# A change to a kernel

A Trainium2 kernel in raw Bass. Each change is traced through the code before it is run; then its result is given, and at the end why.

## The inputs

From the reference program:

~~~python
D_MODEL = 1024
BATCH = 1
SEQ = 512
DEPTH = 1
HEAD_DIM = 64
MIX_WIDTH = D_MODEL
ATTN_WIDTH = MIX_WIDTH // 2
ATTN_Q_HEADS = ATTN_WIDTH // HEAD_DIM
ATTN_KV_HEADS = 2
KV_WIDTH = ATTN_KV_HEADS * HEAD_DIM
WINDOW = 128
ATTN_BLOCK = 128
RWKV_WIDTH = MIX_WIDTH // 4
RWKV_HEADS = RWKV_WIDTH // HEAD_DIM
DECAY_LORA = 64
ICLR_LORA = 64
RWKV_LN_EPS = 64e-5
GLA_VAL_WIDTH = MIX_WIDTH // 4
GLA_HEADS = 4
GLA_VAL_DIM = GLA_VAL_WIDTH // GLA_HEADS
GLA_KEY_WIDTH = GLA_VAL_WIDTH // 2
GLA_KEY_DIM = GLA_KEY_WIDTH // GLA_HEADS
GLA_GATE_LORA = 16
GLA_GATE_NORMALIZER = 16.0
GLA_CHUNK = 64
IN_SPLITS = (ATTN_WIDTH, KV_WIDTH, KV_WIDTH, ATTN_WIDTH,
             3 * RWKV_WIDTH, RWKV_WIDTH,
             GLA_KEY_WIDTH, GLA_KEY_WIDTH, GLA_VAL_WIDTH, GLA_VAL_WIDTH)
IN_WIDTH = 2 * ATTN_WIDTH + 2 * KV_WIDTH + 4 * RWKV_WIDTH + 2 * GLA_KEY_WIDTH + 2 * GLA_VAL_WIDTH
NORM_EPS = 1e-6
DEPTH_2 = 2
N_META = 16
BLOCK_Q = 128
ROPE_THETA = 10000.0
RMS_EPS = 1e-6
def setup_inputs(seed=0):
    out = dict(first_inputs(seed))
    for name, value in second_inputs(seed + 1).items():
        if name != "x":
            out[name + "_2"] = value
    return out
def setup_inputs(seed=0):
    import zlib
    import numpy as np
    out = dict(_drawn_inputs(seed))
    spreads = {}
    factors = {'attn_sinks': 4.357,
     'rwkv_mu_w': 8.0,
     'rwkv_a0': 4.001,
     'rwkv_k_k': 5.165,
     'rwkv_k_a': 2.887,
     'rwkv_ln_w': 3.394,
     'rwkv_ln_b': 4.687,
     'gla_gk_b': 3.448,
     'gla_norm_w': 3.373,
     'da_lambda_q1_2': 8.0,
     'da_subln_2': 3.265,
     'dsa_norm_2': 4.327,
     'dsa_idx_k_norm_2': 5.623,
     'ffn_norm_2': 2.877,
     'ffn_conv_b_2': 2.923}
    for name, (base, spread) in spreads.items():
        noise = np.random.default_rng([zlib.crc32(name.encode()), seed]).standard_normal(out[name].shape)
        drawn = base * np.exp(spread * noise) if base else spread * noise
        out[name] = __import__('jax').numpy.asarray(drawn.astype(out[name].dtype))
    for name, factor in factors.items():
        out[name] = (out[name] * factor).astype(out[name].dtype)
    return out
~~~

## The kernel

This version passes the check below. Parts that the changes do not touch are left out, as marked.

~~~python
import math
from contextlib import ExitStack
import numpy as np
from concourse import mybir
P = 128
D = 1024
KT = D // P
T1 = 512
META = 16
T2 = T1 + META
HALF = T2 // 2
KEEP = META - 4
TK = T2 - KEEP
HALF_K = TK // 2
FFN = 2816
# ... lines 16 to 22 stand in the diff
    ("ada_b", 24), ("norm_pre", 8), ("norm_post", 8), ("mu_rkv", 6), ("mu_w", 8), ("mu_a", 8),
    ("w0", 2), ("a0", 2), ("k_k", 2), ("k_a", 2), ("r_k", 2), ("ln_w", 2), ("ln_b", 2), ("gk_b", 1),
# ... lines 25 to 33 left out
N_ADA = 16
N_GATE = 8
N_IN1 = 26
N_OUT = 8
# ... lines 38 to 40 left out
N_DOWN = 3 * KT
S_IN1 = N_ADA
S_SPLIT = S_IN1 + 1
RING1 = RING // 2
S_OUT1 = S_IN1 + N_IN1
S_DA = S_OUT1 + N_OUT
# ... lines 47 to 53 left out
N_SLOTS = S_DOWN1 + N_DOWN
def build(nc, ins, out_t):
# ... lines 56 to 62 left out
    def sb(name, shape, dt=F32):
        return ctx.enter_context(nc.sbuf_tensor(name, shape, dt))
    def sem(name):
        return ctx.enter_context(nc.semaphore(name))
    class Steps:
        def __init__(self, eng, counter):
            self.eng, self.counter, self.n = eng, counter, 0
        def did(self, ins):
            ins.then_inc(self.counter, 1)
# ... lines 72 to 96 left out
    first = ExitStack()
    ARENA = 31040
    arena = first.enter_context(nc.sbuf_tensor("arena", [P, ARENA], F32))
    ring = first.enter_context(nc.sbuf_tensor("ring", [P, RING, KT * P], F32))
    hn_raw = first.enter_context(nc.sbuf_tensor("hn_raw", [P, KT * (T2 + 1)], F32))
# ... lines 102 to 107 stand in the diff
        def take(self, *dims):
            n = int(np.prod(dims))
            v = self.base[:, self.at:self.at + n]
            self.at += n
            assert self.at <= self.size, (self.at, self.size)
            names = "abcd"[:len(dims)]
            if len(dims) == 1:
                return v
            return v.rearrange("p (" + " ".join(names) + ") -> p " + " ".join(names), **dict(zip(names[:-1], dims[:-1])))
# ... lines 117 to 119 left out
    c1 = Carve(arena, ARENA)
# ... lines 121 to 138 left out
    gz = c1.take(T1)
    low = c1.take(T1)
    glow = c1.take(T1)
# ... lines 142 to 150 left out
    loraW = c1.take(KT, P)
# ... lines 152 to 154 left out
    gate_w = c1.take(D)
    h1_tail_at = c1.at
    c1.take(4, T1)
    cg = Carve(arena[:, att_at:ARENA], ARENA - att_at)
    g_b = norm_tmp[:, 0:T1]
    g_d = cg.take(2, T1)
    g_ql = cg.take(2, T1 // 2)
    g_sq = cg.take(2, T1)
    g_cols = cg.take(16)
    g_kl = cg.take(2, T1)
    g_vt = cg.take(4, 256)
# ... lines 166 to 172 stand in the diff
    g_kd = ch.take(T1)
    g_o = ch.take(2, T1)
    cr = Carve(arena[:, front:ARENA], ARENA - front)
# ... lines 176 to 206 left out
    lvlmask = first.enter_context(nc.sbuf_tensor("lvlmask", [P, 6, 64], F32))
    glamask = first.enter_context(nc.sbuf_tensor("glamask", [P, 7, T1 // 2], U8))
    diagmask = first.enter_context(nc.sbuf_tensor("diagmask", [P, P], U8))
    gblock = first.enter_context(nc.sbuf_tensor("gblock", [P, 256], F32))
    reset64 = first.enter_context(nc.sbuf_tensor("reset64", [P, T1], F32))
    reset128 = first.enter_context(nc.sbuf_tensor("reset128", [P, T1], F32))
    first.close()
    rounded = ExitStack()
    class Overlay:
        def __init__(self):
            self.at = 0
        def take(self, name, at, dims):
            if at > self.at:
                rounded.enter_context(nc.sbuf_tensor("ahead_of_" + name, [P, at - self.at], F32))
            self.at = at + int(np.prod(dims))
            return rounded.enter_context(nc.sbuf_tensor(name, [P, *dims], F32R))
    over = Overlay()
# ... lines 224 to 230 stand in the diff
    w_hi = sb("w_hi", [P, W_RING, KT * P], F32R)
    w_lo = sb("w_lo", [P, W_RING, KT * P], F32R)
# ... lines 233 to 237 left out
    arena2 = second.enter_context(nc.sbuf_tensor("arena2", [P, ARENA2], F32))
# ... lines 239 to 276 left out
    heads_out.enter_context(nc.sbuf_tensor("ahead_of_o_lo", [P, 2 * T2], F32))
    o_lo = heads_out.enter_context(nc.sbuf_tensor("o_lo", [P, KT, T2], F32R))
    heads_out.enter_context(nc.sbuf_tensor("ahead_of_o_hi", [P, ARENA2 - 8 * 2 * T2 - 10 * T2], F32))
    o_hi = heads_out.enter_context(nc.sbuf_tensor("o_hi", [P, KT, T2], F32R))
    heads_out.close()
    third = ExitStack()
    third.enter_context(nc.sbuf_tensor("tables_again", [P, 2 * T2], F32))
# ... lines 284 to 296 left out
    w_loaded = [sem(f"w_loaded{r}") for r in range(RING)]
    hi_loaded = [sem(f"hi_loaded{r}") for r in range(W_RING)]
    lo_summed = [sem(f"lo_summed{r}") for r in range(W_RING)]
    names = """once_dve once_pe once_act r_sums r_pointwise r_inputs r_norm_pe r_norm_dve r_norm_act slot_used params_in x_in consts_in meta_in out_stored dve_step act_step
        c_in c_silu x_in_2 cond_in ada_copied ada_cols lora_in gate_in gate_used norm_sq norm_sum norm_var norm_std hn_ready shift_diff lora_scaled
        lora_done in1_evac zeroed zero_cols
        s1_scores s1_soft s1_exp s1_prob s1_trans s1_pt s1_pv s1_out v1_trans v1_tok
        g_absz g_ln g_cum g_diff tables_in g_exp g_lvl g_score g_taken g_zero g_tr g_trc g_qk g_sc g_sd g_ops g_ost g_osq g_osum g_ovar g_done
                   r_prod r_masked r_tokps r_toksb
        r_n0 r_nready r_tps r_tsb r_xps x_upd r_wps r_wsb r_wtsb r_mps r_ups r_usb r_kps r_sps r_ssb r_dps r_dsb r_yps r_ysb
# ... lines 307 to 313 stand in the diff
    block = ctx.enter_context(nc.Block())
    def bank(b, n=T1):
# ... lines 316 to 339 left out
    def ring_slot(n):
        return ring[:, n % (RING if n < S_IN1 else RING1), :]
    def ring_loaded(n):
        if n < S_IN1:
# ... lines 344 to 352 stand in the diff
        return psum[:, 4 * i + b, :]
# ... lines 354 to 358 left out
        return rmask[:, 256:320].rearrange("p (a m) -> p a m", a=1).to_broadcast([P, n, 64])
# ... lines 360 to 368 stand in the diff
    def g_half(v, lv, late):
# ... lines 370 to 381 left out
    IDX_AT = {9: (0, 4), 10: (4, 8), 11: (8, 10), 12: (10, 12), 13: (12, 14), 14: (14, 16)}
    def idx_step(g, k):
        if g not in IDX_AT:
            return None
        first, end = IDX_AT[g]
# ... lines 387 to 398 left out
    DA_UNITS = [(hd, n) for hd in range(8) for n in range(4)]
# ... lines 400 to 406 left out
    def unit_cols(hd):
        first = DA_UNITS.index((hd, 0))
        return slice(first, first + 4)
# ... lines 410 to 415 left out
        return len(DA_ITEMS) + v + 1 + sum(x <= v for x in LAST_AT)
# ... lines 417 to 426 stand in the diff
    END = (slice(META, META + T1 // 2), slice(META + T1 // 2, T2))
# ... lines 428 to 435 left out
    def tensor_block2(pe):
        mm = nc.tensor.matmul
        def slot(n):
            r, count = w_turn(n)
            pe.wait_ge(lo_summed[r], count)
            return [w.rearrange("p (k m) -> p k m", k=KT) for w in split_at(n)]
# ... lines 442 to 444 left out
        def both(g, w, x, j, k, first, last, parts=ALL):
# ... lines 446 to 451 left out
        def norm_sum(v, parts=ALL):
            pe.wait_ge(S["sq_used"], (KT - 1) * (v - 1))
# ... lines 454 to 456 left out
        def project(s0, groups, v, free, after=None, parts=ALL, between=None):
            for g in groups:
                w = slot(s0 + g)
                free(g)
                for k in range(KT):
                    if g == 0:
                        pe.wait_ge(S["hn_ready"], hn_base(v) + k + 1)
                    last = both(g, w, (hn_hi, hn_lo), k, k, k == 0, k == KT - 1, parts)
                    if k == KT - 1:
                        last.then_inc(S["slot_used"], 1)
# ... lines 467 to 697 left out
        residual(S_DAO, 0, da_o_free, first=2)
# ... lines 699 to 758 left out
        def last_sum(a):
            pe.wait_ge(S["sq_used"], (KT - 1) * 5 + a)
# ... lines 761 to 763 left out
        for a in range(2):
            o = psum[:, 2 * ((KT - 1) % 3) + a, 0:T1 // 2]
            for k in range(FT):
                if a == 0 and k % 8 == 0:
                    w.append(slot(N_SLOTS - 3 + k // 8))
# ... lines 769 to 771 left out
                if a == 1 and k == 3:
# ... lines 773 to 800 stand in the diff
            if n == S_DSA + 6:
                pool.wait_ge(S["norm_var"], 5)
# ... lines 803 to 817 stand in the diff
        if n < S_DA + W_RING:
            act.wait_ge(S["slot_used"], S_DA)
        nc.scalar.activation(split_at(n)[1], split_at(n)[0].bitcast(F32), ACT.Copy, scale=-1.0).then_inc(S["w_negated"], 1)
    def act_block2(act):
# ... lines 822 to 827 left out
        act.dma_start(cosT, ins["cosT"]).then_inc(S["rope_in"], 16)
        act.dma_start(sinT, ins["sinT"]).then_inc(S["rope_in"], 16)
        def ahead(n):
            weight_high(act, n + W_RING - 1)
        def norm_tile(v, k, gain):
            t = tokens(v)
            if v < 6:
                A(hn_hi[:, k, t], h[:, k, t], ACT.Identity, scale=gain(k)).then_inc(S["x_hi"], 1)
            if k >= 3:
                act.wait_ge(S["sq_used"], (KT - 1) * (v - 2) + k - 2)
# ... lines 838 to 854 left out
        def to_tokens(j):
            act.wait_ge(S["v_tr"], 8 + j + 1)
            A(vtok[:, 0:4, j * P:(j + 1) * P], psum[:, 6, :].rearrange("p (n m) -> p n m", n=4), ACT.Copy)
            A(vtok[0:16, 4, j * P:(j + 1) * P], psum[0:16, 7, 0:P], ACT.Copy).then_inc(S["v_tok"], 1)
# ... lines 859 to 984 left out
        act.dma_start(cosT, ins["cosT"]).then_inc(S["rope_in"], 16)
        act.dma_start(sinT, ins["sinT"]).then_inc(S["rope_in"], 16)
# ... lines 987 to 989 left out
        act.wait_ge(S["slot_used"], S_DSA + 1)
# ... lines 991 to 995 left out
        for g in range(2, N_DSA):
            ahead(S_DSA + g)
            for u in range(*IDX_AT.get(g + 1, (0, 0))):
                act.wait_ge(S["i_sc"], u + 1)
                for c in range(2):
                    if u >= 2:
                        act.wait_ge(S["i_acc"], 2 * (u - 2) + c + 1)
                    A(idx_relu(u, c), idx_bank(u, c), ACT.Relu, scale=0.125).then_inc(S["i_relu"], 1)
# ... lines 1004 to 1015 left out
        for k in range(KT - 1):
            A(h[:, k, META:T2], h[:, k, META:T2], ACT.Identity, scale=col("final_norm", k)).then_inc(S["x_hi"], 1)
        act.wait_ge(S["sq_used"], (KT - 1) * 4 + KT - 3)
        for a in range(2):
            act.wait_ge(S["res_done"], 24 + KT + a)
            A(square(6, KT - 1)[:, END[a]], h[:, KT - 1, END[a]], ACT.Square).then_inc(S["norm_sq"], 1)
            if a == 0:
                act.wait_ge(S["norm_var"], 7)
# ... lines 1024 to 1032 stand in the diff
            t = tokens(v)
            if v < 6:
                ve.wait_ge(S["x_hi"], KT * v + k + 1)
                V.scalar_tensor_tensor(out=hn_lo[:, k, t], in0=h[:, k, t], scalar=gain(k), in1=hn_hi[:, k, t].bitcast(F32),
                                       op0=ALU.mult, op1=ALU.subtract).then_inc(S["hn_ready"], 1)
            if k:
                ve.wait_ge(S["norm_sq"], KT * v + k + 1)
                if k > 1:
                    ve.wait_ge(S["sq_used"], (KT - 1) * (v - 2) + k - 1)
                V.tensor_tensor(square_sum(v)[:, t], square_sum(v)[:, t], square(v, k)[:, t], ALU.add).then_inc(S["sq_used"], 1)
        def norm_scale(v):
# ... lines 1044 to 1047 left out
            elif v == 5:
# ... lines 1049 to 1061 left out
        def rope(i, s0, g):
            ve.wait_ge(S["slot_used"], s0 + g + 2)
# ... lines 1064 to 1094 left out
        def da_attention():
# ... lines 1096 to 1132 left out
            def variance(a, b, items):
                ve.wait_ge(S["hd_sum"], items)
                first = esum[:, 2 * a:2 * b:2]
# ... lines 1136 to 1140 left out
            def scale(hd):
# ... lines 1142 to 1147 left out
            def low(j):
# ... lines 1149 to 1180 left out
        def dsa_attention():
            def soft(v):
# ... lines 1183 to 1186 left out
                if p is None:
                    V.tensor_tensor_reduce(out=halves(dsa_prob(v, 0)), in0=psum[:, 2 * (v % 2):2 * (v % 2) + 2, 0:HALF], in1=halves(sel[:, 3, :]),
                                           scale=-0.125, scalar=BIG, op0=ALU.add, op1=ALU.min, accum_out=stat[:, v % 4, 0:1]).then_inc(S["a_max"], 2)
# ... lines 1190 to 1270 left out
                    V.tensor_tensor(c, u_c[:, (g - 1) % 4, t], c, ALU.mult).then_inc(S["prod_done"], 1)
# ... lines 1272 to 1389 left out
        def last_residual(a):
            ve.wait_ge(S["slot_used"], N_SLOTS - 2 + a)
            V.tensor_tensor(h[:, last, END[a]], h[:, last, END[a]], psum[:, 2 * (last % 3) + a, 0:T1 // 2], ALU.add).then_inc(S["res_done"], 1)
        def last_squares(a):
            ve.wait_ge(S["norm_sq"], KT * 7 + a)
            ve.wait_ge(S["sq_used"], last * 4 + last - 1)
            V.tensor_tensor(square_sum(6)[:, END[a]], square_sum(6)[:, END[a]], square(6, last)[:, END[a]], ALU.add).then_inc(S["sq_used"], 1)
# ... lines 1397 to 1399 left out
        def last_inverse(a):
            ve.wait_ge(S["norm_std"], 7 + a)
            V.reciprocal(rs[:, END[a]], rs[:, END[a]]).then_inc(S["final_done"], 1)
        def final(a, tiles):
            ve.wait_ge(S["final_done"], a * (KT + 1) + 1)
            for k in tiles:
                if k < KT - 1:
                    ve.wait_ge(S["x_hi"], KT * 6 + k + 1)
                    V.tensor_tensor(h[:, k, END[a]], h[:, k, END[a]], rs[:, END[a]], ALU.mult).then_inc(S["final_done"], 1)
                else:
                    V.scalar_tensor_tensor(out=h[:, k, END[a]], in0=h[:, k, END[a]], scalar=col("final_norm", k), in1=rs[:, END[a]],
                                           op0=ALU.mult, op1=ALU.mult).then_inc(S["final_done"], 1)
# ... lines 1412 to 1422 left out
    def _(sp):
        sp.dma_start(c_col, ins["c_col"]).then_inc(S["c_in"], 16)
        for k, half in ((0, "x_in"), (4, "x_in_2")):
            sp.dma_start(h[:, k:k + 4, META:T2], ins["xT"][:, k:k + 4, :]).then_inc(S[half], 16)
        for r in range(RING):
# ... lines 1428 to 1464 stand in the diff
                m = 4 * ((i - 8) % 2 if i < 10 else (i - 10) % 4) + r
                dst = (qi_sb if i < 10 else qs if i < 14 else kz)[:, m // 2, :]
                for half, src in enumerate((rope_t(i, 0), rope_t(i, 3))):
                    at = 64 * (m % 2) + 32 * half
                    sp.dma_start(dst[at:at + 32], src[32 * r:32 * r + 32, :]).then_inc(scattered[i % 2], 16)
        for i in range(8, 18):
            dsa_scatter(i)
        def store(a, k, end):
            sp.wait_ge(S["final_done"], (KT + 1) * a + 1 + end)
            sp.dma_start(out_t[:, k:end, END[a].start - META:END[a].stop - META], h[:, k:end, END[a]]).then_inc(S["out_stored"], 16)
# ... lines 1475 to 1477 left out
        sp.wait_ge(S["out_stored"], 16 * 6)
    @block.tensor
    def _(pe):
        mm = nc.tensor.matmul
        def slot(n):
# ... lines 1483 to 1489 stand in the diff
            mm(out, w[0][:, k, :], x_lo, start=False, stop=False)
            return mm(out, w[1][:, k, :], x_hi, start=False, stop=stop)
# ... lines 1492 to 1504 left out
        for q in range(4):
            for m in range(4 * q, 4 * q + 4):
                pe.wait_ge(w_loaded[m % RING], 16 * (m // RING + 1))
# ... lines 1508 to 1511 left out
            last.then_inc(S["slot_used"], 4)
# ... lines 1513 to 1522 left out
        def in1(item, g, between=None):
            w = split_slot(S_IN1 + g)
            free_bank(item)
            for k in range(KT):
                if g == 1:
                    pe.wait_ge(S["hn_ready"], KT + k + 1)
                last = three(in_bank(item), w, k, h1_hi(k), h1_lo(k), k == 0, k == KT - 1)
                if k == KT - 1:
                    last.then_inc(S["slot_used"], 1)
# ... lines 1532 to 1673 left out
        for lv in range(1, 8):
# ... lines 1675 to 1753 left out
        for lv in range(6):
# ... lines 1755 to 1825 left out
        for g in range(N_OUT):
            w = split_slot(S_OUT1 + g)
            for j, k in enumerate(MIX_ORDER):
                if g == 0:
                    pe.wait_ge(S["hn_ready"], 2 * KT + j + 1)
                last = three(bank(OUT_BANKS[g]), w, k, mix_hi(k), mix_lo(k), j == 0, j == KT - 1)
            last.then_inc(S["slot_used"], 1)
        pe.wait_ge(S["y_sum"], KT - 1)
# ... lines 1834 to 1836 left out
    def _(pool):
        g = nc.gpsimd
        g.memset(zb[:, :, 0:1], 0.0).then_inc(S["zeroed"], 1)
        def g_distance(lv):
            n = T1 // (2 << lv)
            e, b = g_e(lv), g_b.rearrange("p (n w) -> p n w", w=2 << lv)
# ... lines 1843 to 1860 stand in the diff
                    pool.wait_ge(S["r_masked"], 4 * i + 4)
                else:
                    pool.wait_ge(S["r_tps"], 2 * (lv - 2) + i + 1)
                    if lv == 2:
# ... lines 1865 to 1870 stand in the diff
        A = nc.scalar.activation
# ... lines 1872 to 1881 left out
        for q in range(4):
            act.wait_ge(S["slot_used"], 4 * q + 4)
            A(ada_row[:, q, :], psum[:, 2 + q, :], ACT.Copy).then_inc(S["ada_copied"], 1)
# ... lines 1885 to 1892 stand in the diff
            elif item == 0:
                act.wait_ge(S["lora_done"], 1)
            elif item < 13:
                act.wait_ge(S["lora_done"], 2 + item - 8)
            else:
                act.wait_ge(S["slot_used"], S_IN1 + item - 5 + 1)
            return in_bank(item)
        def evac(dst, item, func=ACT.Copy, part=slice(0, P), **kw):
# ... lines 1901 to 1907 stand in the diff
        evac(low[64:P, :], 0, part=slice(64, P)).then_inc(done, 1)
        ahead(1)
        take(1)
        evac(glow, 1).then_inc(done, 1)
# ... lines 1912 to 1928 left out
        evac(gz, 12, ACT.Identity, bias=col("gk_b")).then_inc(done, 1)
# ... lines 1930 to 1938 left out
        A(v1tok, psum[:, 7, 0:512].rearrange("p (a b) -> p a b", a=4), ACT.Copy).then_inc(S["v1_tok"], 1)
# ... lines 1940 to 1948 left out
        def s1_copy(u):
# ... lines 1950 to 1952 left out
            if u >= 2:
                act.wait_ge(S["s1_pv"], u - 1)
            A(pt1[:, u % 2, 0:w], psum[:, 6, 0:w], ACT.Copy).then_inc(S["s1_pt"], 1)
        LATE = ([(zb[:, j, 1:T1 + 1], 1.0) for j in range(6)] + [(gq, 32.0 ** -0.5), (gk, 1.0)] + [(gv[:, j, :], 1.0) for j in range(2)]
                + [(rgate[:, j, :], 1.0) for j in range(2)] + [(ggate[:, j, :], 1.0) for j in range(2)])
        def late(j):
# ... lines 1959 to 1961 left out
            evac(dst, ALONE + j, scale=f).then_inc(done, 1)
        def g_power(lv):
            act.wait_ge(S["g_diff"], lv + 1)
            A(g_e(lv), g_e(lv), ACT.Exp, scale=1.0 / 16).then_inc(S["g_exp"], 1)
# ... lines 1966 to 1969 left out
        for u in range(16):
            while 8 * taken + 7 <= 7 * u + 6 and taken < 14:
                late(taken)
                taken += 1
# ... lines 1974 to 1981 stand in the diff
        act.wait_ge(S["g_cum"], 2)
        A(g_d[:, 1, :], g_d[:, 1, :], ACT.Exp, scale=1.0 / 16).then_inc(S["g_exp"], 1)
        A(g_d[:, 0, :], g_b, ACT.Exp, scale=1.0 / 16).then_inc(S["g_exp"], 1)
        for j in range(2):
            act.wait_ge(S["g_tr"], j + 1)
# ... lines 1987 to 1994 stand in the diff
        for i in range(2):
            last = A(r_sq[:, i, :], zk[:, i, :], ACT.Square, scale=col("k_k", i))
        last.then_inc(S["r_pointwise"], 1)
        A(r_dec, sg, ACT.Copy, scale=-math.exp(-0.5)).then_inc(S["r_pointwise"], 1)
        act.wait_ge(S["r_inputs"], 1)
        A(r_e[:, E_DOWN], r_b, ACT.Exp, scale=-1.0)
        A(r_e[:, E_UP], r_b, ACT.Exp).then_inc(S["r_pointwise"], 1)
        for i in range(2):
            last = A(r_bon[:, i, :], asig[:, i, :], ACT.Identity, scale=col("k_a", i), bias=small[:, 40 + i:41 + i])
# ... lines 2004 to 2010 left out
        for c in range(4):
            act.wait_ge(S["g_ops"], c + 1)
            A(g_o[:, 0:2, c * P:(c + 1) * P], psum[:, c % 2, 0:2 * P].rearrange("p (j t) -> p j t", j=2), ACT.Copy).then_inc(S["g_ost"], 1)
# ... lines 2014 to 2019 left out
        def r_tokens(k):
            act.wait_ge(S["r_tokps"], k + 1)
            m = 2 * TURNS[k]
            A(r_tok[:, m:m + 2, :, :], psum[:, 4 * (k % 2) + 3, :].rearrange("p (u q m) -> p u q m", u=2, q=4), ACT.Copy).then_inc(S["r_toksb"], 1)
        def r_copy(dst, i, b, **kw):
            return A(items(dst, i), r_bank(i, b).rearrange("p (u m) -> p u m", u=8), ACT.Copy, **kw)
        for lv in range(6):
# ... lines 2027 to 2035 left out
        for i in range(2):
            act.wait_ge(S["r_wps"], 2 + 2 * i + 2)
            r_copy(r_wt, i, 1, scale=-1.0).then_inc(S["r_wsb"], 1)
            act.wait_ge(S["r_ups"], i + 1)
            r_copy(r_ub, i, 3).then_inc(S["r_usb"], 1)
        def out_high(k):
            A(mix_hi(k), mix[:, k, :], ACT.Copy).then_inc(S["x_hi"], 1)
        for i in range(2):
            act.wait_ge(S["r_yps"], i + 1)
            A(sg[:, i, :], r_bank(i, 2), ACT.Copy).then_inc(S["r_ysb"], 1)
        act.wait_ge(S["s1_out"], 16)
# ... lines 2047 to 2059 left out
        for i in range(2):
            act.wait_ge(S["r_done"], i + 1)
# ... lines 2062 to 2069 stand in the diff
        A(y1(N_OUT - 1), bank(OUT_BANKS[N_OUT - 1]), ACT.Copy)
        for n in range(S_DA, S_DA + W_RING - 1):
            weight_high(act, n)
# ... lines 2073 to 2076 left out
    def _(ve):
# ... lines 2078 to 2090 left out
        for q in range(4):
# ... lines 2092 to 2095 left out
            for j in range(2):
                V.tensor_scalar(h1[:, k + j, 1:T1 + 1], h1[:, k + j, 1:T1 + 1], small[:, 8 + k + j:9 + k + j], ada[:, 4 * q + j:4 * q + j + 1],
                                ALU.mult, ALU.add).then_inc(S["hn_ready"], 1)
            if q:
                ve.wait_ge(S["hn_ready"], k)
                for j in (k - 2, k - 1):
                    V.tensor_tensor(zb_d(j), h1[:, j, 0:T1], h1[:, j, 1:T1 + 1], ALU.subtract).then_inc(S["shift_diff"], 1)
        ve.wait_ge(S["hn_ready"], KT)
        for k in range(KT - 2, KT):
            V.tensor_tensor(zb_d(k), h1[:, k, 0:T1], h1[:, k, 1:T1 + 1], ALU.subtract).then_inc(S["shift_diff"], 1)
        ve.wait_ge(S["lora_in"], 16)
# ... lines 2107 to 2119 stand in the diff
            st.link(V.tensor_tensor(dmix, zb[:, j, 0:T1], zb[:, j, 1:T1 + 1], ALU.subtract))
            st.link(V.scalar_tensor_tensor(out=zb[:, j, 1:T1 + 1], in0=dmix, scalar=col("mu_rkv", j), in1=zb[:, j, 1:T1 + 1],
                                           op0=ALU.mult, op1=ALU.add))
        def gate_sum(j):
            ve.wait_ge(S["c_silu"], 2)
            ve.wait_ge(S["gate_in"], 16 * (j + 1))
            if j:
# ... lines 2127 to 2141 stand in the diff
            w = 256 if n else P
            o = 24 + 8 * (u % 2)
# ... lines 2144 to 2146 left out
            for s in range(2):
                st.did(V.tensor_tensor_reduce(out=p1[:, u % 2, s, 0:w], in0=psum[:, 2 * (u % 2) + s, 0:w],
                                              in1=alibi[:, g + 4 * s, 256 - w:256], scale=0.125, scalar=-BIG, op0=ALU.add, op1=ALU.max,
# ... lines 2150 to 2153 left out
            V.tensor_tensor(small[:, o + 6:o + 8], sinks, small[:, o:o + 2], ALU.subtract)
# ... lines 2155 to 2164 left out
        def s1_gate(u):
            n, g = divmod(u, 4)
            t = slice(n * P, (n + 1) * P)
# ... lines 2168 to 2179 stand in the diff
                s1_gate(u - 1)
            if 2 <= u < 8:
                token_mix(u - 2)
            elif u >= 8:
                gate_sum(u - 8)
            if u == 3:
                ve.wait_ge(S["consts_in"], 16 * 9)
                V.tensor_tensor_scan(g_b, reset128[:, :], gz, 0.0, ALU.mult, ALU.add).then_inc(S["g_cum"], 1)
        s1_gate(15)
        ve.wait_ge(S["in1_evac"], ITEMS)
        ve.wait_ge(S["s1_out"], 16)
        ve.wait_ge(S["s1_pv"], 16)
        ve.wait_ge(S["g_cum"], 1)
# ... lines 2193 to 2199 stand in the diff
            if lv == 0:
                ve.wait_ge(S["g_zero"], 1)
# ... lines 2202 to 2217 left out
        def g_state():
# ... lines 2219 to 2221 left out
            st.settle()
            st.link(V.scalar_tensor_tensor(out=g_s[:, 1, :], in0=g_s[:, 0, :], scalar=g_d[:, 0, 2 * P - 1:2 * P], in1=g_s[:, 1, :], op0=ALU.mult, op1=ALU.add))
# ... lines 2224 to 2233 stand in the diff
        g_state()
        g_level(2)
# ... lines 2236 to 2247 left out
        V.tensor_tensor(r_dec, r_b, r_dec, ALU.subtract).then_inc(S["r_inputs"], 1)
# ... lines 2249 to 2306 left out
        for lv in range(1, 5):
# ... lines 2308 to 2339 left out
        def out_low(j):
            k = MIX_ORDER[j]
            ve.wait_ge(S["x_hi"], KT + j + 1)
            V.tensor_tensor(mix_lo(k), mix[:, k, :], mix_hi(k).bitcast(F32), ALU.subtract).then_inc(S["hn_ready"], 1)
# ... lines 2344 to 2365 left out
        def add_squares(g):
            ve.wait_ge(S["norm_sq"], KT + g + 1)
# ... lines 2368 to 2378 stand in the diff
        ve.wait_ge(S["gate_used"], N_GATE)
# ... lines 2380 to 2386 stand in the diff
def _groups(w):
# ... lines 2388 to 2403 left out
def _layout(a):
# ... lines 2405 to 2412 left out
    lora1 = np.concatenate([one["rwkv_w1"], one["rwkv_a1"]], axis=1)
# ... lines 2414 to 2437 left out
    weights = np.concatenate(streams, axis=0)
# ... lines 2439 to 2508 left out
def kernel(**inputs):
# ... lines 2510 to 2516 stand in the diff
    r = run_bass_kernel_spmd(nc, [arrays], core_ids=[0])
    got = r.results[0]["out_t"]
    return np.ascontiguousarray(got.transpose(2, 1, 0).reshape(1, T1, D))
~~~

## The check

Each version is built for the chip and then run in the instruction-level simulator with its race detector on. The run must end, and the outputs must be finite and agree with the reference within bounds. A version can fail by a data race, a semaphore race, a deadlock, NaN or inf, wrong values, a read of memory that it has not written, or a refusal by the build. The simulator fills memory that was never written with NaN and refuses most reads of bytes that still belong to an earlier tile. The race detector takes semaphore waits and drains, with what follows from them, as order. Queue order serves between TensorE's matmuls and transposes, except in the row-tile case below; on another engine it does not order a compute instruction's write after an earlier compute instruction's read, whatever the distance. It also counts as data races, when nothing orders them, two engines on one PSUM bank and 32-partition quadrant, reads included; two matmuls from different row tiles of one tiling mode into one bank and quadrant; and two Pool instructions in which different Q7 cores both read or both write the same 16 partitions, the cores being counted from each operand's start partition. A wait on an engine's compute instruction covers its earlier compute instructions. Most reads of SBUF or PSUM bytes last written under another tensor's name are refused, padding included.

## Change 1, to the kernel above

~~~diff
--- before.py
+++ after.py
@@ -16,7 +16,6 @@
 FT = FFN // P
 RING = 8
 W_RING = 4
-SPLIT = 2
 BIG = 1e30
 LAMBDA_INIT = 0.8 - 0.6 * math.exp(0.0)
 COLUMNS = [
@@ -102,6 +101,7 @@
     hn1 = hn_raw[:, 0:KT * T2].rearrange("p (k t) -> p k t", k=KT)
     h1 = hn_raw[:, 0:KT * (T1 + 1)].rearrange("p (k t) -> p k t", k=KT)
     norm_tmp = first.enter_context(nc.sbuf_tensor("norm_tmp", [P, T2], F32))
+    g_es = first.enter_context(nc.sbuf_tensor("g_es", [P, 4, T1], F32))
     class Carve:
         def __init__(self, base, size):
             self.base, self.size, self.at = base, size, 0
@@ -166,7 +166,6 @@
     g_kt = cg.take(4, P)
     g_s = cg.take(3, 256)
     g_qe = cg.take(T1)
-    g_es = cg.take(2, T1)
     g_end = att_at - front + cg.at
     ch = Carve(hn_raw, KT * (T2 + 1))
     g_at = ch.take(4, T1)
@@ -224,7 +223,7 @@
     mix_r = over.take("mix_r", mix_at, (KT, T1))
     mix_hi_r = over.take("mix_hi_r", front + r_tok_at, (KT, T1))
     h1_tail_r = over.take("h1_tail_r", h1_tail_at, (4, T1))
-    ring_r = over.take("ring_r", ARENA + RING1 * KT * P, (RING1, KT * P))
+    ring_r = over.take("ring_r", ARENA, (RING, KT * P))
     h1_r = over.take("h1_r", ARENA + RING * KT * P, (KT, T1 + 1))
     rounded.close()
     ARENA2 = 29376
@@ -307,7 +306,7 @@
                 r_done x1_done
             rope_in rope_read rope_done v_ch v_tr v_tok a_sc a_max a_exp a_prob a_tr a_pt a_pv a_o
             hd_sq hd_sum hd_var hd_std hd_tr o_last_tr o_last_hi o_last hd_done res_done u_evac conv_done silu_done a_ready
-            w_hi_done w_split_d w_negated sq_used x_hi o_hi o_split prod_done a_hi_done final_done y_sum
+            w_negated sq_used x_hi o_hi o_split prod_done a_hi_done final_done y_sum
                     i_sc i_relu i_acc sel_done sel_spread q_last""".split()
     scattered = [sem(f"scattered{i}") for i in range(2)]
     S = {n: sem(n) for n in names}
@@ -344,9 +343,9 @@
             return w_loaded[n % RING], 16 * (n // RING + 1)
         return w_loaded[n % RING1], 16 * (S_IN1 // RING + (n - S_IN1) // RING1 + 1)
     def ring_hi(n):
-        return ring_r[:, n % SPLIT, :]
+        return ring_r[:, n % RING1, :]
     def ring_lo(n):
-        return ring_r[:, SPLIT + n % SPLIT, :]
+        return ring_r[:, RING1 + n % RING1, :]
     MIX_ORDER = (0, 1, 2, 3, 6, 7, 4, 5)
     OUT_BANKS = (2, 6, 1, 5, 3, 7, 0, 4)
     def r_bank(i, b):
@@ -360,9 +359,10 @@
     def r_last(i, c):
         return 2 + 2 * (c - 1) + i + 1
     def g_e(lv):
-        return (low, glow, gz, g_es[:, 0, :], g_es[:, 1, :], low, glow)[lv]
+        return (low, glow, gz)[lv] if lv < 3 else g_es[:, lv - 3, :]
     def y1(g):
         return y1_buf[:, g, :]
+    DISTANCES = 16
     G_STATE_AT = ((7, 0), (7, 256), (4, 0))
     def g_o_sq(j):
         return g_sq[:, j, :]
@@ -417,10 +417,8 @@
     HIGH_UNITS = {(None, 1): (0, 4), **{(p, 3): (p, p + 1) for p in range(4, 7)}}
     def hn_base(v):
         return KT * (v + 1)
-    def split_of(n):
-        return S["w_split_d"], n - S_SPLIT + 1
     def w_turn(n):
-        return (n - S_DA) % W_RING, 16 * ((n - S_DA) // W_RING + 1)
+        return n % W_RING, 16 * ((n - S_SPLIT) // W_RING + 1)
     def split_at(n):
         r = w_turn(n)[0]
         return w_hi[:, r, :], w_lo[:, r, :]
@@ -773,28 +771,32 @@
                     last_sum(0)
             last.then_inc(S["slot_used"], 1)
         last_sum(1)
+    def high_load(pool, n):
+        if n >= N_SLOTS:
+            return
+        if n < S_DA:
+            pool.wait_ge(S["slot_used"], n - RING + 1 if n < S_IN1 + RING1 else n - RING1 + 1)
+            nc.gpsimd.dma_start(ring_hi(n), ins["weights"][n]).then_inc(hi_loaded[w_turn(n)[0]], 16)
+            return
+        if n >= S_DA + W_RING:
+            pool.wait_ge(S["slot_used"], n - W_RING + 1)
+        nc.gpsimd.dma_start(split_at(n)[0], ins["weights"][n]).then_inc(hi_loaded[w_turn(n)[0]], 16)
+    def low_sum(pool, n):
+        if n >= N_SLOTS:
+            return
+        pool.wait_ge(S["w_negated"], n - S_SPLIT + 1)
+        if n < S_DA:
+            nc.gpsimd.dma_start(ring_lo(n), ins["weights"][n], accum_op=ALU.add).then_inc(lo_summed[w_turn(n)[0]], 16)
+        else:
+            nc.gpsimd.dma_start(split_at(n)[1], ins["weights"][n], accum_op=ALU.add).then_inc(lo_summed[w_turn(n)[0]], 16)
     def pool_block2(pool):
         g = nc.gpsimd
-        def high_load(n):
-            if n >= N_SLOTS:
-                return
-            if n >= S_DA + W_RING:
-                pool.wait_ge(S["slot_used"], n - W_RING + 1)
-            g.dma_start(split_at(n)[0], ins["weights"][n]).then_inc(hi_loaded[w_turn(n)[0]], 16)
-        def low_sum(n):
-            if n >= N_SLOTS:
-                return
-            pool.wait_ge(S["w_negated"], n - S_DA + 1)
-            g.dma_start(split_at(n)[1], ins["weights"][n], accum_op=ALU.add).then_inc(lo_summed[w_turn(n)[0]], 16)
         def output_rests(base):
             for k in range(KT):
                 pool.wait_ge(S["o_hi"], base + k + 1)
                 g.tensor_tensor(o_lo[:, k, :], oT[:, k, :], o_hi[:, k, :].bitcast(F32), ALU.subtract).then_inc(S["o_split"], 1)
-        pool.wait_ge(S["hn_ready"], 3 * KT)
-        for n in range(S_DA, S_DA + W_RING):
-            high_load(n)
         for n in range(S_DA, S_DA + W_RING - 1):
-            low_sum(n)
+            low_sum(pool, n)
         pool.wait_ge(S["norm_var"], 3)
         g.memset(da_qlast, 0.0).then_inc(S["zeroed"], 1)
         for n in range(S_DA, N_SLOTS):
@@ -803,15 +805,17 @@
                 g.memset(qlast, 0.0).then_inc(S["zeroed"], 1)
             if n == S_DSAO:
                 output_rests(8)
-            low_sum(n + W_RING - 1)
-            high_load(n + W_RING)
+            high_load(pool, n + W_RING)
+            low_sum(pool, n + W_RING - 1)
     def weight_high(act, n):
         if n >= N_SLOTS:
             return
         if n < S_DA:
-            act.wait_ge(S["slot_used"], n - SPLIT + 1 if n >= S_SPLIT + SPLIT else S_IN1)
-            act.wait_ge(*ring_loaded(n))
-            nc.scalar.activation(ring_hi(n), ring_slot(n), ACT.Copy).then_inc(S["w_hi_done"], 1)
+            r, count = w_turn(n)
+            act.wait_ge(hi_loaded[r], count)
+            if n < S_SPLIT + RING1:
+                act.wait_ge(S["slot_used"], S_IN1)
+            nc.scalar.activation(ring_lo(n), ring_hi(n).bitcast(F32), ACT.Copy, scale=-1.0).then_inc(S["w_negated"], 1)
             return
         r, count = w_turn(n)
         act.wait_ge(hi_loaded[r], count)
@@ -1024,9 +1028,6 @@
                 A(rs[:, END[0]], rs[:, END[0]], ACT.Sqrt).then_inc(S["norm_std"], 1)
         act.wait_ge(S["norm_var"], 8)
         A(rs[:, END[1]], rs[:, END[1]], ACT.Sqrt).then_inc(S["norm_std"], 1)
-    def weight_low(ve, n):
-        ve.wait_ge(S["w_hi_done"], n - S_SPLIT + 1)
-        nc.vector.tensor_tensor(ring_lo(n), ring_slot(n), ring_hi(n).bitcast(F32), ALU.subtract).then_inc(S["w_split_d"], 1)
     def vector_block2(ve, st):
         V = nc.vector
         def norm_tile(v, k, gain):
@@ -1428,37 +1429,28 @@
             if r == 4:
                 sp.dma_start(cols[:, :], ins["columns"]).then_inc(S["params_in"], 16)
             sp.dma_start(ring[:, r, :], ins["weights"][r]).then_inc(w_loaded[r], 16)
-        def refill(n):
-            if n < S_IN1 + RING1:
-                sp.wait_ge(S["slot_used"], n - RING + 1)
-            elif n < S_SPLIT + RING1:
-                sp.wait_ge(S["slot_used"], n - RING1 + 1)
-            else:
-                sp.wait_ge(*split_of(n - RING1))
+        for n in range(RING, S_IN1 + 1):
+            sp.wait_ge(S["slot_used"], n - RING + 1)
             sp.dma_start(ring_slot(n), ins["weights"][n]).then_inc(ring_loaded(n)[0], 16)
-        for n in range(RING, S_IN1):
-            refill(n)
-        sp.dma_start(loraW, ins["lora1"]).then_inc(S["lora_in"], 16)
-        for n in range(S_IN1, S_IN1 + 6):
-            refill(n)
+            if n == S_IN1 - 1:
+                sp.dma_start(loraW, ins["lora1"]).then_inc(S["lora_in"], 16)
+        sp.wait_ge(S["slot_used"], S_IN1)
         sp.dma_start(lora2, ins["lora2"]).then_inc(S["c_in"], 16)
         sp.dma_start(cond, ins["cond"]).then_inc(S["cond_in"], 16)
         sp.dma_start(ident[:, :], ins["ident"]).then_inc(S["tables_in"], 16)
         sp.dma_start(alibi, ins["alibi"]).then_inc(S["tables_in"], 16)
-        for n in range(S_IN1 + 6, S_IN1 + 10):
-            refill(n)
+        sp.wait_ge(S["slot_used"], S_IN1 + 5)
         sp.dma_start(h[:, :, 0:META], ins["metaT"]).then_inc(S["meta_in"], 16)
         for dst, name in ((bones, "bones"), (causalf[:, :], "causalf"), (rmask[:, :], "rmask"),
                           (lvlmask[:, :, :], "lvlmask"), (glamask[:, :, :], "glamask"), (diagmask[:, :], "diagmask"), (gblock[:, :], "gblock"),
                           (reset64[:, :], "reset64"), (reset128[:, :], "reset128")):
             sp.dma_start(dst, ins[name]).then_inc(S["consts_in"], 16)
-        for n in range(S_IN1 + 10, S_DA):
-            refill(n)
-            j = n - S_IN1 - 20
-            if 0 <= j < N_GATE:
-                if j:
-                    sp.wait_ge(S["gate_used"], j)
-                sp.dma_start(gate_w, ins["gate_w"][j]).then_inc(S["gate_in"], 16)
+        for j in range(N_GATE):
+            if j:
+                sp.wait_ge(S["gate_used"], j)
+            else:
+                sp.wait_ge(S["slot_used"], S_IN1 + 12)
+            sp.dma_start(gate_w, ins["gate_w"][j]).then_inc(S["gate_in"], 16)
         def dsa_scatter(i):
             sp.wait_ge(S["rope_done"], i + 1)
             for r in range(4):
@@ -1483,7 +1475,8 @@
             pe.wait_ge(*ring_loaded(n))
             return ring_slot(n).rearrange("p (k m) -> p k m", k=KT)
         def split_slot(n):
-            pe.wait_ge(*split_of(n))
+            r, count = w_turn(n)
+            pe.wait_ge(lo_summed[r], count)
             return [w(n).rearrange("p (k m) -> p k m", k=KT) for w in (ring_hi, ring_lo)]
         def three(out, w, k, x_hi, x_lo, start, stop):
             mm(out, w[0][:, k, :], x_hi, start=start, stop=False)
@@ -1843,18 +1836,24 @@
             edge = b[:, :, (1 << lv) - 1:1 << lv].to_broadcast([P, n, 1 << lv])
             g.tensor_tensor(g_half(e, lv, 1), b[:, :, 1 << lv:2 << lv], edge, ALU.subtract)
             g.tensor_tensor(g_half(e, lv, 0), edge, b[:, :, 0:1 << lv], ALU.subtract).then_inc(S["g_diff"], 1)
-        pool.wait_ge(S["g_cum"], 1)
-        pool.wait_ge(S["lora_done"], 6)
-        for lv in range(3):
-            g_distance(lv)
-        pool.wait_ge(S["slot_used"], S_IN1 + N_IN1)
+        def next_slot(n):
+            if n + RING1 < S_DA:
+                high_load(pool, n + RING1)
+            if n + RING1 - 1 < S_DA:
+                low_sum(pool, n + RING1 - 1)
+        for n in range(S_SPLIT, S_SPLIT + RING1 - 1):
+            high_load(pool, n)
+        for n in range(S_SPLIT, S_SPLIT + RING1 - 2):
+            low_sum(pool, n)
+        for n in range(S_IN1, S_OUT1):
+            next_slot(n)
+            lv = n - S_IN1 - DISTANCES
+            if lv == 0:
+                pool.wait_ge(S["g_cum"], 1)
+                pool.wait_ge(S["lora_done"], 6)
+            if 0 <= lv < 7:
+                g_distance(lv)
         g.memset(g_at, 0.0).then_inc(S["g_zero"], 1)
-        pool.wait_ge(S["s1_out"], 16)
-        pool.wait_ge(S["s1_pv"], 16)
-        for lv in range(3, 7):
-            if lv >= 5:
-                pool.wait_ge(S["g_lvl"], lv - 4)
-            g_distance(lv)
         for lv in range(1, 6):
             for i in range(2):
                 if lv == 1:
@@ -1865,6 +1864,11 @@
                         pool.wait_ge(S["x_upd"], i + 1)
                 g.tensor_tensor(items(r_n[:, lv % 2], i), items(r_pr, i)[:, :, 0, :], lvlmask[:, lv:lv + 1, :].to_broadcast([P, 8, 64]),
                                 ALU.mult).then_inc(S["r_nready"], 1)
+        for n in range(S_OUT1, S_DA):
+            next_slot(n)
+        pool.wait_ge(S["hn_ready"], 3 * KT)
+        for n in range(S_DA, S_DA + W_RING):
+            high_load(pool, n)
         pool_block2(pool)
     @block.scalar
     def _(act):
@@ -1885,8 +1889,8 @@
         for k in range(KT):
             act.wait_ge(S["hn_ready"], k + 1)
             A(h1_hi(k), h1[:, k, 1:T1 + 1], ACT.Copy).then_inc(S["x_hi"], 1)
-        weight_high(act, S_SPLIT)
-        weight_high(act, S_SPLIT + 1)
+        for n in range(S_SPLIT, S_SPLIT + RING1 - 1):
+            weight_high(act, n)
         def take(item):
             if item < 8 and item != 0:
                 act.wait_ge(S["slot_used"], S_IN1 + item + 1)
@@ -1901,7 +1905,7 @@
             return A(dst, in_bank(item)[part], func, **kw)
         def ahead(g):
             act.wait_ge(S["slot_used"], S_IN1 + g + 1)
-            weight_high(act, S_IN1 + g + SPLIT)
+            weight_high(act, S_IN1 + g + RING1 - 1)
         done = S["in1_evac"]
         take(0)
         evac(low[0:64, :], 0, ACT.Tanh, slice(0, 64))
@@ -1974,8 +1978,8 @@
             s1_copy(u)
             if u + 1 < 16:
                 s1_exp(u + 1)
-            if 8 <= u < 11:
-                g_power(u - 8)
+            if 9 <= u < 16:
+                g_power(u - 9)
         while taken < 14:
             late(taken)
             taken += 1
@@ -1987,8 +1991,6 @@
             A(g_vt[:, :, j * P:(j + 1) * P], psum[:, 4 + j, 0:512].rearrange("p (c m) -> p c m", c=4), ACT.Copy).then_inc(S["g_trc"], 1)
         act.wait_ge(S["g_tr"], 3)
         A(g_kt[:, 0:3, :], psum[:, 6, 0:384].rearrange("p (c m) -> p c m", c=3), ACT.Copy).then_inc(S["g_trc"], 1)
-        for lv in range(3, 7):
-            g_power(lv)
         zk = zb[:, 2:4, 1:T1 + 1]
         for i in range(2):
             A(r_kk[:, i, :], zk[:, i, :], ACT.Copy, scale=col("k_k", i))
@@ -2062,8 +2064,8 @@
             out_high(4 + i)
         for g in range(N_OUT):
             act.wait_ge(S["slot_used"], S_OUT1 + g + 1)
-            if g + SPLIT < N_OUT:
-                weight_high(act, S_OUT1 + g + SPLIT)
+            if g + RING1 - 1 < N_OUT:
+                weight_high(act, S_OUT1 + g + RING1 - 1)
             if g < N_OUT - 1:
                 A(y1(g), bank(OUT_BANKS[g]), ACT.Copy)
             A(hn1[:, g, 0:T1], bank(OUT_BANKS[g]), ACT.Square).then_inc(S["norm_sq"], 1)
@@ -2107,13 +2109,11 @@
         for k in range(KT):
             V.tensor_scalar(loraW[:, k, 0:64], loraW[:, k, 0:64], col("mu_w", k), None, ALU.mult)
             V.tensor_scalar(loraW[:, k, 64:P], loraW[:, k, 64:P], col("mu_a", k), None, ALU.mult).then_inc(S["lora_scaled"], 1)
-        weight_low(ve, S_SPLIT)
         ve.wait_ge(S["slot_used"], S_SPLIT)
         ve.wait_ge(S["shift_diff"], KT)
         for k in range(KT):
             ve.wait_ge(S["x_hi"], k + 1)
             V.tensor_tensor(h1_lo(k), h1[:, k, 1:T1 + 1], h1_hi(k).bitcast(F32), ALU.subtract).then_inc(S["hn_ready"], 1)
-        weight_low(ve, S_SPLIT + 1)
         ve.wait_ge(S["zeroed"], 1)
         def token_mix(j):
             ve.wait_ge(S["in1_evac"], ALONE + 1 + j)
@@ -2127,15 +2127,10 @@
                 ve.wait_ge(S["gate_used"], j)
             V.tensor_tensor_reduce(out=gate_w, in0=gate_w, in1=cond, scale=1.0, scalar=0.0,
                                    op0=ALU.mult, op1=ALU.add, accum_out=ada[:, N_ADA + j:N_ADA + j + 1]).then_inc(S["gate_used"], 1)
-        for g in range(1, 8):
-            weight_low(ve, S_IN1 + g + SPLIT)
         ve.wait_ge(S["in1_evac"], 13)
         V.scalar_tensor_tensor(out=norm_tmp[:, 0:T1], in0=gz, scalar=-1.0, in1=gz, op0=ALU.mult, op1=ALU.min).then_inc(S["g_absz"], 1)
-        weight_low(ve, S_IN1 + 8 + SPLIT)
         ve.wait_ge(S["g_ln"], 1)
         st.link(V.scalar_tensor_tensor(out=gz, in0=gz, scalar=0.0, in1=norm_tmp[:, 0:T1], op0=ALU.min, op1=ALU.subtract))
-        for g in range(9, 12):
-            weight_low(ve, S_IN1 + g + SPLIT)
         ve.wait_ge(S["tables_in"], 32)
         def s1_max(u):
             n, g = divmod(u, 4)
@@ -2168,12 +2163,8 @@
             ve.wait_ge(S["s1_pv"], u + 1)
             V.tensor_tensor(mix[:, g, t], psum[:, 7, 0:P], agate[:, g, t], ALU.mult).then_inc(S["s1_out"], 1)
         s1_max(0)
-        split = 0
         for u in range(16):
             s1_normalise(u)
-            while 8 * split + 7 <= 7 * u + 6 and split < 14:
-                weight_low(ve, S_IN1 + 12 + split + SPLIT)
-                split += 1
             if u + 1 < 16:
                 s1_max(u + 1)
             if u >= 1:
@@ -2193,7 +2184,7 @@
         b128 = g_b.rearrange("p (n w) -> p n w", w=P)
         V.tensor_tensor(g_d[:, 1, :].rearrange("p (n w) -> p n w", w=P), b128[:, :, P - 1:P].to_broadcast([P, 4, P]), b128, ALU.subtract).then_inc(S["g_cum"], 1)
         def g_level(lv):
-            ve.wait_ge(S["g_exp"], lv + 1 if lv < 3 else lv + 3)
+            ve.wait_ge(S["g_exp"], lv + 1)
             V.tensor_tensor(g_ql[:, lv % 2, :].rearrange("p (n w) -> p n w", w=1 << lv), g_half(gq, lv, 1), g_half(g_e(lv), lv, 1), ALU.mult)
             V.tensor_tensor(g_kl[:, lv % 2, :], gk, g_e(lv), ALU.mult).then_inc(S["g_lvl"], 1)
         def g_take(lv):
@@ -2224,10 +2215,10 @@
             V.scalar_tensor_tensor(out=g_s[:, 2, :], in0=g_s[:, 1, :], scalar=g_d[:, 0, 3 * P - 1:3 * P], in1=g_s[:, 2, :],
                                    op0=ALU.mult, op1=ALU.add).then_inc(S["g_sc"], 1)
         g_level(0)
-        ve.wait_ge(S["g_exp"], 4)
+        ve.wait_ge(S["g_exp"], 8)
         V.tensor_tensor(g_kd, gk, g_d[:, 1, :], ALU.mult).then_inc(S["g_qk"], 1)
         g_level(1)
-        ve.wait_ge(S["g_exp"], 5)
+        ve.wait_ge(S["g_exp"], 9)
         V.tensor_tensor(g_qe, gq, g_d[:, 0, :], ALU.mult).then_inc(S["g_qk"], 1)
         V.tensor_scalar(small[:, 40:42], col("k_a", 0, 2), -1.0, 1.0, ALU.mult, ALU.add)
         g_take(0)
@@ -2368,11 +2359,8 @@
             if g > 1:
                 ve.wait_ge(S["y_sum"], g - 1)
             V.tensor_tensor(hn1[:, 0, 0:T1], hn1[:, 0, 0:T1], hn1[:, g, 0:T1], ALU.add).then_inc(S["y_sum"], 1)
-        for g in range(N_OUT - SPLIT):
-            if g > 1:
-                add_squares(g - 1)
-            weight_low(ve, S_OUT1 + g + SPLIT)
-        add_squares(N_OUT - SPLIT - 1)
+        for g in range(1, 6):
+            add_squares(g)
         V.tensor_copy(identb[:, :], ident[:, :])
         V.tensor_scalar(causalb[:, :], causalf[:, :], -1.0, None, ALU.mult)
         V.tensor_copy(eye16b[0:16, :].rearrange("p (a m) -> p a m", a=8), ident[0:16, 0:16].rearrange("p (a m) -> p a m", a=1).to_broadcast([16, 8, 16]))
@@ -2380,7 +2368,7 @@
         st.link(V.tensor_tensor(ada[:, 16:24], ada[:, 16:24], col("ada_b", 16, 8), ALU.add))
         st.link(V.tensor_tensor(small[:, 16:24], ada[:, 16:24], col("norm_post", 0, 8), ALU.mult))
         V.tensor_tensor(stat2[:, 0:2], col("lam_q", 0, 2), col("lam_k", 0, 2), ALU.mult).then_inc(S["once_dve"], 1)
-        for g in range(N_OUT - SPLIT, N_OUT):
+        for g in range(6, N_OUT):
             add_squares(g)
         vector_block2(ve, st)
     ctx.close()
@@ -2510,7 +2498,7 @@
     import concourse.bacc as bacc
     from concourse.bass_utils import run_bass_kernel_spmd
     arrays = {f"in_{k}": np.ascontiguousarray(v) for k, v in _layout(inputs).items()}
-    nc = bacc.Bacc("TRN2", target_bir_lowering=False, num_devices=1)
+    nc = bacc.Bacc("TRN2", target_bir_lowering=False, num_devices=1, dynamic_dma_scratch_size=8192)
     ins = {k[3:]: nc.dram_tensor(k, v.shape, mybir.dt.from_np(v.dtype), kind="ExternalInput").ap() for k, v in arrays.items()}
     out_t = nc.dram_tensor("out_t", (P, KT, T1), mybir.dt.float32, kind="ExternalOutput").ap()
     build(nc, ins, out_t)
~~~

### Trace

1. Hunks in order.
 - `SPLIT` is removed.
 - `g_es` becomes its own tensor of 4×512 F32 and leaves the `cg` carve.
 - `ring_r` covers all 8 ring slots.
 - Semaphores `w_hi_done` and `w_split_d` go.
 - `ring_hi`/`ring_lo` take slots n%4 and 4+n%4.
 - `g_e` uses `g_es` for levels 3 to 6, and `DISTANCES`=16.
 - `w_turn` counts from S_SPLIT.
 - `high_load`/`low_sum` are shared and extended to slots 17–49; in block 2 their order is swapped.
 - `weight_high` negates `ring_hi` into `ring_lo`; `weight_low` is deleted.
 - SP loads ring slots only up to weight 16, with new waits for constants and gates.
 - `split_slot` waits on `lo_summed`.
 - Pool streams weights and computes all seven distances.
 - ACT runs all `g_power` calls at u=9..15.
 - DVE loses its splits, and its `g_exp` counts change.
 - The DMA scratch becomes 8192.

2. Constants: S_IN1=16, S_SPLIT=17, RING1=4, S_OUT1=42, S_DA=50. `w_turn(n)` gives r=n%4 and count 16*((n-17)//4+1). n=17 gives (1,16), n=20 gives (0,16), n=21 gives (1,32). n=50 gives (2,144), the ninth of 18,22,…,50. The counts match one increment of 16 per slot across both blocks.

3. Does the first fill overwrite live weights? Weight 16 goes to ring slot 0, and `w_loaded[0]` reaches 48 after weights 0, 8 and 16, which equals `ring_loaded(16)`. Weights 17, 18, 19 go to slots 1, 2, 3 after `slot_used` ≥ 10, 11, 12, over weights 9, 10, 11; `slot_used` moves in fours, so 12 covers all three. Weight 20 goes to slot 0 after 17, when weight 16 is used. The low halves 5, 6, 7, 4 held weights 13, 14, 15, 12; `if n < S_SPLIT + RING1: act.wait_ge(S["slot_used"], S_IN1)` closes them. For n≥21 `ahead(g)` waits 17+g = n-2, more than the n-3 needed.

4. Names: `ring_r` sits at ARENA and ends at ARENA+8192, where `h1_r` starts, and `ring` follows `arena` directly. Halves are written by DMA and ACT under `ring_r` and read by PE under `ring_r`. Weight 16 is written and read as `ring`. No slot is read under a foreign name.

5. Legality: a cast to F32R and an accumulate both need the Pool queue; the Trainium skill's DMA page ties cast and accumulate to SWDGE, and both DMAs are `nc.gpsimd.dma_start`. An accumulate reads its destination, so it must follow the negation: `pool.wait_ge(S["w_negated"], n - S_SPLIT + 1)`. ACT increments in order: 17, 18, 19, then `ahead(1)` gives 20, `ahead(25)` gives 44, and OUT g=0..4 gives 45..49.

6. Can two DMAs share a semaphore turn? Slot 21 on `hi_loaded[1]` is issued after slot 17 was used; PE had waited for `lo_summed`, which followed ACT's wait on `hi_loaded`. Slot 50 waits only `hn_ready` ≥ 24, which may precede use of slot 46. Pool has, however, already passed `low_sum(49)` and so `w_negated` ≥ 33, meaning ACT had seen the high half of 46 land. `low_sum(50)` needs `w_negated` ≥ 34, and ACT's `weight_high(50)` waits `slot_used` ≥ 50, so `lo_summed[2]` for 46 is consumed. No mixing.

7. Deadlock in streaming? Before the loop Pool issues high 17–19 and low 17, 18. `next_slot(16)`: high 20 (slot 16 used), low 19. `next_slot(17)`: high 21 needs slot 17 used, whose low half is issued; low 20 needs ACT's `ahead(1)`, which waits 18. In general PE needs low n, issued at iteration n-3 after slot n-3 is used. `next_slot(41)`: high 45 and low 44. After the r levels, `next_slot(42)` issues high 46 after slot 42, and low 45 after ACT at g=0. OUT uses 42–44 meanwhile. Closed.

8. Do the distances stall this? Level lv runs at n=32+lv. At n=32, `g_cum` ≥ 1 comes from DVE at u=3, while slots to 35 are already summed; `8*taken+7 <= 7*u+6` needs only late 0–2 at u=3. At u=9 ACT has passed late 7, so slot 35 was used, and `g_power(0)` needs late 4. At u=15 late 13 is done, and `g_power(6)` needs `w_negated` of 41, which is late 10. No cycle.

9. Do distances touch live bytes? Levels 0–2 keep `g_cum` and `lora_done` ≥ 6. Levels 3–6 go to the new `g_es`, so the removed `s1_out`, `s1_pv` and `g_lvl` waits protected bytes no longer used. `g_at` lies over h1 in `hn_raw`; the removed wait for 42 is replaced by `high_load(45)`, which waits 45-4+1=42 before the memset.

10. `g_exp`: levels make 1..7, `g_d[1]` makes 8, `g_d[0]` makes 9. DVE waits lv+1, 8 and 9, in agreement. ACT's removed wait on the late `g_diff` also carried `s1_out` and `s1_pv`; ACT now has `g_cum` ≥ 2 first, which DVE posts after those waits. It carried `g_lvl` ≥ 2 as well, but low and glow were still in use for levels 5 and 6, so r buffers that ACT writes there next would have clashed already.

11. DVE: `add_squares` runs 1..5, then 6, 7, as before (N_OUT-2=6). The table copies after it follow `norm_sq` ≥ 14, itself after slot 47 is used, which is at least the old implied order. In the attention loop `s1_*` and `token_mix` carry their own waits; some lines of `s1_max` are left out.

12. SP: `lora2` shares `c_in`, but 16 used slots imply c_col was consumed. Gates wait `gate_used` j in turn, and the first waits 28, reachable without gates. The placement of `cond`, `alibi` and `gate_w` is left out, so their earlier arrival over shared bytes cannot be tested.

13. Block 2 swap: `high_load(n+4)` waits slot n used, then low n+3. PE on slots n..n+2 has all three low halves by iteration n-1. The final three-slot group: low N-1 comes at iteration N-4, where `high_load` returns. No cycle unless PE holds four slots, which no printed line does.

14. Space: `g_es` adds 4*512*4=8192 bytes per partition. With a 16 KiB default carveout, 8192 frees the same amount. The full total cannot be formed. A weight's high load has 128 rows of 4 KiB, some nine descriptors per engine and side, small for the ring.

15. Forecast: no fault was found in the printed lines. The riskiest new access is the accumulate into `ring_lo`, closed by `w_negated` with the `slot_used` waits; the left-out placements and `cr` after the smaller `g_end` leave doubt. A pass is expected.

Verdict before the run: it passes the check (chance of passing: 74 in 100).

### Result

The version passed the check. It also gave the right result on a Trainium2 chip.

## Why change 1 passed

A near version failed with a semaphore race:

~~~text
SemaphoreRace: Pool (I-14096) increments semaphore 109:hi_loaded1 from 128 to 144 and is not ordered after Activation (I-15390)'s wait for it >= 128, which can be met by Pool (I-14066) (incremented it to 128) and also by this update: on hardware the wait may pass after either.
~~~

From that version to this one:

~~~diff
--- before.py
+++ after.py
@@ -1865,9 +1865,9 @@
                 g.tensor_tensor(items(r_n[:, lv % 2], i), items(r_pr, i)[:, :, 0, :], lvlmask[:, lv:lv + 1, :].to_broadcast([P, 8, 64]),
                                 ALU.mult).then_inc(S["r_nready"], 1)
+        for n in range(S_OUT1, S_DA):
+            next_slot(n)
         pool.wait_ge(S["hn_ready"], 3 * KT)
         for n in range(S_DA, S_DA + W_RING):
             high_load(pool, n)
-        for n in range(S_OUT1, S_DA):
-            next_slot(n)
         pool_block2(pool)
     @block.scalar
~~~

The riskiest place is the hand-over on Pool from the last ring slots (42 to 49) to block 2's first loads (50 to 53), because both count on the same `hi_loaded` semaphores.

Turn 1 serves slots 17, 21, …, 45, 49, 53. By `w_turn`, ACT's `weight_high` waits for 128 at slot 45 and 144 at slot 49.

The near version ran `high_load(pool, n)` for 50 to 53 before `next_slot(n)` for 42 to 49. After slot 45's load, the next increment of `hi_loaded1` was therefore slot 53's. The last wait before it was `pool.wait_ge(S["hn_ready"], 3 * KT)`. Neither it nor Pool's earlier waits (`low_sum(44)` and the r levels) follow the completion of slot 45's load or ACT's wait for it, which stands in ACT's output loop, after the `out_high` calls. The message shows this as "from 128 to 144", unordered after Activation's wait for `>= 128`. The slots of the two Pool ids, 45 and 53, follow from the count; the message does not print them.

In the passing order slot 49 comes next. Its load waits for `slot_used` 46, so slot 45 was used; PE had waited on `lo_summed`, which follows `w_negated` and hence ACT's wait. At `next_slot(46)`, `low_sum(49)` waits for `w_negated` 33, which puts ACT's wait for slot 49 before slot 53's load. The deciding rule is that a wait must not be meetable by a later increment that is ordered neither after the wait nor after the increments that it counts.

The trace in hindsight. The forecast was right. Step 6 decided it: `hn_ready` alone "may precede use of slot 46", but Pool "has, however, already passed `low_sum(49)`", and 49-17+1 = 33. That is the order the near version lost. Step 6 worked it through for slot 50; the same 33 covers 51 to 53. Steps 8, 11 and 12 rest partly on left-out lines (the body of `late`, `s1_max`, the places of `cond` and `gate_w`). The close of step 10 ("would have clashed already") and the carveout sum of step 14 are partly guesses. The pass of the check settles these doubts for the checker: no race, no deadlock, and the space suffices. The separate chip run gave the right result.

To carry over. When two load loops on one queue share per-turn semaphores, recount each increment in issue order, and check that the next load on a turn is ordered after the consumer's wait for the previous one or after the previous load's completion; a wait on an unrelated semaphore may not give that order.
